# A change to a kernel

A Trainium2 kernel in Tile for eight cores. Each change is traced through the code before it is run; then its result is given, and at the end why.

## The reference

~~~python
import jax, jax.numpy as jnp
from jax import lax
import numpy as np
D_MODEL = 2048
BATCH = 1
SEQ = 256
DEPTH = 1
CHUNK = 64
GLA_HEADS = 4
GLA_V = D_MODEL // 2
GLA_DV = GLA_V // GLA_HEADS
GLA_DK = GLA_DV // 2
GLA_QK = GLA_HEADS * GLA_DK
GLA_LOWRANK = 16
GLA_TAU = 16.0
CONV_WIDTH = D_MODEL // 2
CONV_K = 3
D_FF = 11 * D_MODEL // 4
EPS = 1e-6
SPLITS = (GLA_QK, GLA_QK, GLA_V, GLA_V, GLA_LOWRANK,
          CONV_WIDTH, CONV_WIDTH, CONV_WIDTH, D_MODEL, D_MODEL)
N_IN = sum(SPLITS)
kernel_name = "hybrid_gla_shortconv_convffn_adaln"
def rmsnorm(x, g):
    xf = x.astype(jnp.float32)
    y = xf * lax.rsqrt(jnp.mean(xf * xf, axis=-1, keepdims=True) + EPS)
    return (y * g.astype(jnp.float32)).astype(x.dtype)
def causal_dwconv(x, w):
    k = w.shape[0]
    s = x.shape[1]
    xp = jnp.pad(x, ((0, 0), (k - 1, 0), (0, 0)))
    y = w[0] * xp[:, 0:s]
    for i in range(1, k):
        y = y + w[i] * xp[:, i:i + s]
    return y
def gla_chunked(q, k, v, log_a):
    b, s, h, dk = q.shape
    dv = v.shape[-1]
    nc = s // CHUNK
    def to_chunks(t):
        return t.reshape(b, nc, CHUNK, h, t.shape[-1]).transpose(1, 0, 3, 2, 4)
    def step(state, inp):
        q_c, k_c, v_c, a_c = inp
        cum = jnp.cumsum(a_c, axis=2)
        cum_end = cum[:, :, -1:, :]
        k_dec = k_c * jnp.exp(cum_end - cum)
        state = (jnp.exp(cum_end[:, :, 0, :])[..., None] * state
                 + jnp.einsum('bhld,bhle->bhde', k_dec, v_c))
        o_c = jnp.einsum('bhld,bhde->bhle', q_c, state)
        return state, o_c
    s0 = jnp.zeros((b, h, dk, dv), jnp.float32)
    _, o = lax.scan(step, s0, (to_chunks(q), to_chunks(k), to_chunks(v), to_chunks(log_a)))
    return o.transpose(1, 0, 3, 2, 4).reshape(b, s, h, dv)
def token_mixer(h, w_in, w_a2, b_a2, gla_norm_g, w_out_gla, conv_mix_w, w_out_conv, w_o):
    bsz, s, _ = h.shape
    split_idx = [int(i) for i in np.cumsum(SPLITS)[:-1]]
    q, k, v, r, lr, cb, cc, cx, ga, gb = jnp.split(h @ w_in, split_idx, axis=-1)
    log_a = jax.nn.log_sigmoid((lr @ w_a2 + b_a2).astype(jnp.float32)) / GLA_TAU
    heads = lambda t, d: t.astype(jnp.float32).reshape(bsz, s, GLA_HEADS, d)
    o = gla_chunked(heads(q, GLA_DK) * (GLA_DK ** -0.5), heads(k, GLA_DK),
                    heads(v, GLA_DV), heads(log_a, GLA_DK))
    o = rmsnorm(o, gla_norm_g).astype(h.dtype).reshape(bsz, s, GLA_V)
    y_a = (o * jax.nn.silu(r)) @ w_out_gla
    y_b = (cb * causal_dwconv(cc * cx, conv_mix_w)) @ w_out_conv
    m = jax.nn.sigmoid(ga) * y_a + jax.nn.sigmoid(gb) * y_b
    return m @ w_o
def channel_mixer(h, w_up, ffn_conv_w, w_down):
    gate, up = jnp.split(h @ w_up, 2, axis=-1)
    return (jax.nn.gelu(causal_dwconv(gate, ffn_conv_w)) * up) @ w_down
def setup_float32(seed: int = 0) -> dict:
    key = jax.random.key(0)
    ks = jax.random.split(key, 16)
    nrm = lambda k, shape, scale: jax.random.normal(k, shape, jnp.float32) * scale
    return {
        "x": nrm(ks[0], (BATCH, SEQ, D_MODEL), 1.0),
        "c": nrm(ks[1], (BATCH, D_MODEL), 1.0),
        "w_ada": nrm(ks[2], (DEPTH, D_MODEL, 6 * D_MODEL), 0.5 * D_MODEL ** -0.5),
        "b_ada": nrm(ks[3], (DEPTH, 6 * D_MODEL), 0.01),
        "norm_g": 1.0 + nrm(ks[4], (DEPTH, 4, D_MODEL), 0.05),
        "w_in": nrm(ks[5], (DEPTH, D_MODEL, N_IN), D_MODEL ** -0.5),
        "w_a2": nrm(ks[6], (DEPTH, GLA_LOWRANK, GLA_QK), GLA_LOWRANK ** -0.5),
        "b_a2": nrm(ks[7], (DEPTH, GLA_QK), 0.1),
        "gla_norm_g": 1.0 + nrm(ks[8], (DEPTH, GLA_DV), 0.05),
        "w_out_gla": nrm(ks[9], (DEPTH, GLA_V, D_MODEL), GLA_V ** -0.5),
        "conv_mix_w": nrm(ks[10], (DEPTH, CONV_K, CONV_WIDTH), 0.5),
        "w_out_conv": nrm(ks[11], (DEPTH, CONV_WIDTH, D_MODEL), CONV_WIDTH ** -0.5),
        "w_o": nrm(ks[12], (DEPTH, D_MODEL, D_MODEL), D_MODEL ** -0.5),
        "w_up": nrm(ks[13], (DEPTH, D_MODEL, 2 * D_FF), D_MODEL ** -0.5),
        "ffn_conv_w": nrm(ks[14], (DEPTH, CONV_K, D_FF), 0.5),
        "w_down": nrm(ks[15], (DEPTH, D_FF, D_MODEL), D_FF ** -0.5),
    }
def reference_float32(x, c, w_ada, b_ada, norm_g, w_in, w_a2, b_a2, gla_norm_g, w_out_gla,
              conv_mix_w, w_out_conv, w_o, w_up, ffn_conv_w, w_down):
    for l in range(DEPTH):
        mod = jax.nn.silu(c) @ w_ada[l] + b_ada[l]
        sh1, sc1, g1, sh2, sc2, g2 = [t[:, None, :] for t in jnp.split(mod, 6, axis=-1)]
        h = rmsnorm(x, norm_g[l, 0]) * (1.0 + sc1) + sh1
        y = token_mixer(h, w_in[l], w_a2[l], b_a2[l], gla_norm_g[l], w_out_gla[l],
                        conv_mix_w[l], w_out_conv[l], w_o[l])
        x = x + g1 * rmsnorm(y, norm_g[l, 1])
        h = rmsnorm(x, norm_g[l, 2]) * (1.0 + sc2) + sh2
        y = channel_mixer(h, w_up[l], ffn_conv_w[l], w_down[l])
        x = x + g2 * rmsnorm(y, norm_g[l, 3])
    return x
_drawn_inputs = setup_float32
def setup_float32(seed=0):
    import zlib
    import numpy as np
    out = dict(_drawn_inputs(seed))
    spreads = {}
    factors = {'b_ada': 3.39, 'b_a2': 7.13, 'gla_norm_g': 7.474}
    for name, (base, spread) in spreads.items():
        noise = np.random.default_rng([zlib.crc32(name.encode()), seed]).standard_normal(out[name].shape)
        drawn = base * np.exp(spread * noise) if base else spread * noise
        out[name] = __import__('jax').numpy.asarray(drawn.astype(out[name].dtype))
    for name, factor in factors.items():
        out[name] = (out[name] * factor).astype(out[name].dtype)
    return out
def setup_inputs():
    return {k: jnp.asarray(v).astype(jnp.bfloat16) for k, v in setup_float32(0).items()}
def reference(**inputs):
    out = reference_float32(**{k: v.astype(jnp.float32) for k, v in inputs.items()})
    return jax.tree.map(lambda v: v.astype(jnp.bfloat16), out)
~~~

## The kernel

This version passes the check below. Parts that the changes do not touch are left out, as marked.

~~~python
import numpy as np
import ml_dtypes
from concourse import bass, mybir
from concourse.expressions import smax
AF = mybir.ActivationFunctionType
OP = mybir.AluOpType
BF = mybir.dt.bfloat16
F32 = mybir.dt.float32
ET = mybir.EngineType
EIGHT = ("core_a", "core_b", "hbm")
G = [list(range(8))]
EPS = 1e-6
QS = 128.0 ** -0.25
# ... lines 14 to 29 left out
def kernel(tc, ins, outs):
    nc = tc.nc
    out = outs[0]
    V, A, P, T, SP = nc.vector, nc.scalar, nc.gpsimd, nc.tensor, nc.sync
# ... lines 34 to 40 left out
    pid = SP.partition_id()
    t4 = smax(pid - 4, 0)
    j4 = pid % 4
    c4 = pid // 4
# ... lines 45 to 49 left out
    def load(o, i, depth=4, after=None):
        d = SP.dma_start(out=o, in_=i)
        if len(loads) >= depth:
            tc.add_manual_dep(d.ins, loads[-depth].ins.name, DEP, reason="in flight")
        if after is not None:
            tc.add_manual_dep(d.ins, after.ins.name, DEP, reason="yield to an exchange")
        loads.append(d)
        return d
    wada = ins["w_ada"][0].rearrange("(t p) n -> p t n", p=128)
    win = ins["w_in"][0].rearrange("(t p) n -> p t n", p=128)
# ... lines 60 to 65 left out
    H = (0, 1)
# ... lines 67 to 72 left out
    ):
        cst = sb.tile([128, 393], BF, name="cst")
# ... lines 75 to 77 left out
        msk = sb.tile([128, 2], F32, name="msk")
        wa2 = sb.tile([17, 128], BF, name="wa2")
        ones = sb.tile([128, 128], BF, name="ones")
        epsT = sb.tile([128, 1], F32, name="epsT")
        ident = cst[:, 0:128]
# ... lines 83 to 85 left out
        A.dma_start(out=Q[:], in_=ins["c"][0].rearrange("(r p) -> r p", p=128))
        A.dma_start(out=cst[:], in_=cst_d[:])
        A.preload_act_table_set("natural_log_exp_and_others")
        bada = ins["b_ada"][0].rearrange("(j n) -> j n", j=6)
        P.dma_start(out=P6[3:9, 0:256], in_=bada[:, bass.ds(pp * 256, 256)])
        P.dma_start(out=P6[13:17, 0:256], in_=ins["norm_g"][0][:, bass.ds(pp * 256, 256)])
        P.dma_start(out=P6[9:12, 0:256], in_=ins["conv_mix_w"][0][:, bass.ds(tp_ * 256, 256)])
        P.dma_start(out=P6[12:13, 0:256], in_=ins["gla_norm_g"][:, :])
        P.dma_start(out=P6[0:3, :], in_=ins["ffn_conv_w"][0])
        P.dma_start(out=msk[:], in_=msk_d[bass.ds(pp, 1)].rearrange("a p m -> (a p) m"))
        P.dma_start(out=wa2[0:16, :], in_=ins["w_a2"][0][:, bass.ds(jp * 128, 128)])
        P.dma_start(out=wa2[16:17, :], in_=ins["b_a2"][:, bass.ds(jp * 128, 128)])
        P.dma_start(out=btt[:], in_=btt_d[:])
        xt = [sb.tile([128, 2048], BF, name=f"xt{h}", tag=f"xt{h}") for h in H]
        ada1 = sb.tile([128, 16, 2, 256], BF, name="ada1", tag="ada")
        wlr = sb.tile([128, 16, 16], BF, name="wlr")
# ... lines 102 to 104 left out
        wz2, wz3, wz1, wga, wgb = wza[:, :, 0], wza[:, :, 1], wzb[:, :, 0], wzb[:, :, 1], wzc
        wout = sb.tile([128, 2, 8, 256], BF, name="wout", tag="wout")
        wob = sb.tile([128, 2, 2048], BF, name="wob", tag="wob")
        xsb = sb.tile([128, 2, 256], BF, name="xsb")
        for h in H:
            for q in range(2):
                load(xt[h][64 * q : 64 * q + 64, :], x[128 * h + 64 * q : 128 * h + 64 * q + 64, :])
        for k in range(0, 16, 4):
            for j in range(2):
# ... lines 114 to 130 stand in the diff
        def params():
            pt = acc.tile([128, 6, 18], BF, name="pt", tag="acc")
            for b in range(6):
                w = 128 if b < 5 else 64
                T.transpose(pt[0:w, b, 0:17], P6[:, 128 * b : 128 * b + w], ident[0:17, 0:17])
# ... lines 136 to 142 stand in the diff
        mg3 = sb.tile([128, 256], F32, name="mg3")
        og_all = [sb.tile([128, 8, 2, 128], BF, name=f"oga{h}", tag=f"oga{h}") for h in H]
        ypt = [sb.tile([128, 2048], BF, name=f"ypt{h}") for h in H]
        yr = [sb.tile([128, 2048], BF, name=f"yr{h}", tag=f"yr{h}") for h in H]
        h2g = [sb.tile([128, 8, 2, 128], BF, name=f"h2g{h}") for h in H]
        ypt2 = ypt
        def ag(c, sem, dst, src, pat="R p f -> S p R f", **kw):
            inc = c.remote_dma_broadcast_einops(dst, src, remote_sem=sem, repeat=pat, **kw)
            c.wait_inc(sem, inc, acquire=[dst])
        def a2a(c, sem, dst, src):
            inc = c.remote_dma_broadcast_einops(dst, src, remote_sem=sem, rearrange="R (S t) f -> S (R t) f")
            c.wait_inc(sem, inc, acquire=[dst])
        def warm(n):
            wj = gsp.tile([128, 128], F32, name="wj", tag="gs")
            for _ in range(n):
                T.matmul(wj[:], ident, ident, start=True, stop=True)
        def fold(src, name):
            yp = acc.tile([128, 256], F32, name=f"yp{name}", tag="acc")
            for b in range(8):
                T.matmul(yp[:], cst[:, 265 - b : 393 - b], src[:, 256 * b : 256 * b + 256], start=b == 0, stop=b == 7)
            return yp
        hT = sb.tile([128, 16, 256], BF, name="hT", tag="hT")
        def xstat(h):
# ... lines 166 to 169 left out
            V.scalar_tensor_tensor(junk[:, 1, :], xt[h][:, 1024:2048], 1.0, xt[h][:, 1024:2048], OP.mult, OP.mult, accum_out=rx[:, 1:2])
            V.tensor_tensor(r[:], rx[:, 0:1], rx[:, 1:2], OP.add)
            A.activation(r[:], r[:], AF.Ln, scale=1.0 / 2048, bias=epsT[:])
            A.activation(r[:], r[:], AF.Exp, scale=-0.5)
            return r
        def xscale(h, r):
            V.tensor_scalar(xt[h][:], xt[h][:], r[:], None, OP.mult)
        def xpose(h, q):
            tp = acc.tile([128, 4, 128], F32, name="tp", tag="acc")
            for b in range(4):
                c = 512 * q + 128 * b
                T.matmul(tp[:, b, :], xt[h][:, c : c + 128], ident, start=True, stop=True)
# ... lines 182 to 204 stand in the diff
            shared_outs=[mg1[:]],
            sems=1,
        ) as cc:
            sems = list(cc.sems)
            def matvec(dst, wt):
                for m in range(2):
                    for k in range(16):
                        T.matmul(dst[:, m : m + 1], wt[:, k, 128 * m : 128 * m + 128], sc[:, k], start=k == 0, stop=k == 15)
            mo1 = sb.tile([128, 2, 2], F32, name="mo1")
            bc1 = sb.tile([128, 2], F32, name="bc1")
            V.tensor_scalar(bc1[:], pT[:, 0:2, 4], 1.0, None, OP.add)
            for m in range(2):
                mo1d = V.tensor_scalar(mo1[:, 1, m : m + 1], mp[1][m][:], bc1[:, m : m + 1], pT[:, m, 13:14], OP.add, OP.mult)
                A.activation(mo1[:, 0, m : m + 1], mp[0][m][:], AF.Identity, bias=pT[:, m, 3:4])
            ag(cc, sems[0], mg1[:], mo1[:].rearrange("p j m -> p (j m)"))
            xpose(1, 2)
            xpose(1, 3)
            warm(14)
        with tc.collective(
            replica_groups=G,
            shared_outs=[mg2[:], mgb[:], og_all[0][:], og_all[1][:], yr[0][:], yr[1][:], h2g[0][:], h2g[1][:]],
# ... lines 226 to 260 stand in the diff
            def proj2(wt, name):
                zp = acc.tile([128, 2, 256], F32, name=name, tag="acc")
                for m in range(2):
                    proj(zp[:, m, :], wt, 128 * m)
                return zp
            z1 = sb.tile([128, 2, 256], BF, name="z1")
            z2 = sb.tile([128, 2, 256], BF, name="z2")
            ece = sb.tile([128, 4], F32, name="ece")
            kd = sb.tile([128, 2, 128], BF, name="kd")
            vt = sb.tile([128, 2, 2, 128], BF, name="vt")
            st = sb.tile([128, 4, 256], F32, name="st", tag="st")
            stb = sb.tile([128, 4, 256], BF, name="stb")
            u = sb.tile([128, 2, 258], BF, name="u")
            V.memset(u[:, :, 0:2], 0.0)
            sr = sb.tile([128, 2, 256], BF, name="sr")
            cv = sb.tile([128, 2, 256], F32, name="cv")
# ... lines 277 to 359 stand in the diff
                sp_ = gsp.tile([128, 256], F32, name="sp_", tag="gs")
                T.matmul(sp_[:], kd[p, h, :], vt[p, h].rearrange("p m d -> p (m d)"), start=True, stop=True)
                if q == 0:
                    V.tensor_copy(st[:, q, :], sp_[:])
# ... lines 364 to 376 stand in the diff
                    T.matmul(ssp[:], ones[:], sq[:, m, :], start=m == 0, stop=m == 1)
                A.activation(ro[:, 0, :], ssp[:], AF.Ln, scale=1.0 / 256, bias=epsT[:])
                A.activation(ro[:], ro[:], AF.Exp, scale=-0.5)
                for h in H:
                    hc = hcs[h]
# ... lines 382 to 406 stand in the diff
                for i in range(2):
                    yab = acc.tile([128, 2, 128], F32, name="yab", tag="acc")
                    for m in range(2):
                        for k in range(8):
                            T.matmul(yab[:, m, :], wout[:, i, k, 128 * m : 128 * m + 128], og_all[h][:, 4 * i + k // 2, k % 2, :], start=k == 0, stop=k == 7)
                    V.tensor_tensor(sg[:, i, :, hc], sg[:, i, :, hc], yab[:], OP.mult)
                V.tensor_tensor(mT[h][:], sg[:, 0, :, hc], sg[:, 1, :, hc], OP.add)
            def mixb(h, hooks={}):
                for n in range(4):
                    wp = acc.tile([128, 512], F32, name="wp", tag="acc")
                    for k in range(2):
                        T.matmul(wp[:], mT[h][:, k, :], wob[:, k, 512 * n : 512 * n + 512], start=k == 0, stop=k == 1)
                    if n % 2:
                        V.tensor_copy(ypt[h][:, 512 * n : 512 * n + 512], wp[:])
                    else:
                        A.copy(ypt[h][:, 512 * n : 512 * n + 512], wp[:])
                    if n in hooks:
                        hooks[n]()
                a2a(cc, sems[4 + h], yr[h][:], ypt[h][:])
            x1 = [sb.tile([128, 256], F32, name=f"x1{h}") for h in H]
            def mida(h):
                yp = fold(yr[h], f"y{h}")
# ... lines 429 to 437 stand in the diff
                T.matmul(sp[:], btt[:], ss[:], start=True, stop=True)
# ... lines 439 to 448 stand in the diff
                A.activation(junk[:], x1[h][:], AF.Square, accum_out=ss[:])
                S["x", h] = ss
            def midt(h):
                S["r2", h] = rs2(S["x", h], f"x{h}")
            def midc(h):
                h2 = sb.tile([128, 256], BF, name=f"h2{h}")
                V.tensor_scalar(h2[:], x1[h][:], S["r2", h][:], None, OP.mult)
                tp = trp.tile([128, 2, 128], F32, name="h2p", tag="tr")
                for m in range(2):
                    T.matmul(tp[:, m, :], h2[:, 128 * m : 128 * m + 128], ident, start=True, stop=True)
                h2t = sb.tile([128, 2, 128], BF, name=f"h2t{h}")
                V.tensor_copy(h2t[:].rearrange("p m (b t) -> p m b t", b=8), tp[:].rearrange("p m (t b) -> p m b t", b=8))
                S["h2t", h] = h2t
            def rows(src, n, name):
                hi = sb.tile([128, n, 16], BF, name=f"hi{name}")
                lo = sb.tile([128, n, 16], BF, name=f"lo{name}")
                bc = src.to_broadcast([128, n, 16])
                V.tensor_copy(hi[:], bc)
                V.tensor_tensor(lo[:], bc, hi[:], OP.subtract)
                def go():
                    rp = gsp.tile([16, n, 128], F32, name=f"rp{name}", tag="gs")
                    for i in range(n):
                        T.matmul(rp[:, i, :], hi[:, i, :], ident, start=True, stop=False)
                        T.matmul(rp[:, i, :], lo[:, i, :], ident, start=False, stop=True)
# ... lines 473 to 477 left out
            wug = sb.tile([128, 16, 448], BF, name="wug", tag="zb")
            wuu = sb.tile([128, 16, 448], BF, name="wuu", tag="zc")
            for g in range(2):
                for k in range(0, 16, 4):
                    load(wu0[:, k : k + 4, g, :], wup[:, k : k + 4, bass.ds(pid * 704 + 5632 * g, 256)], depth=3)
            for g, t in enumerate((wug, wuu)):
                for k in range(0, 16, 2):
# ... lines 485 to 505 stand in the diff
            V.scalar_tensor_tensor(m2b[:, 1, :], pT[:, 0:2, 7], 1.0, mpb[:, 1, :], OP.add, OP.add)
# ... lines 507 to 512 stand in the diff
            ada3 = sb.tile([128, 16, 256], BF, name="ada3", tag="wout")
            for k in range(0, 16, 4):
                load(ada3[:, k : k + 4, :], wada[:, k : k + 4, bass.ds(pid * 256 + 5 * 2048, 256)], depth=4)
            wda = sb.tile([128, 6, 1024], BF, name="wda", tag="ada")
            wdc = sb.tile([128, 6, 512], BF, name="wdc", tag="adab")
            wdd = sb.tile([128, 6, 512], BF, name="wdd", tag="wob")
            wdload(0, wda, 0)
            wdload(1, wda, 512)
            wdload(2, wdc, 0)
            wdload(3, wdd, 0)
# ... lines 523 to 529 stand in the diff
            fw = pT
            h2mt = sb.tile([128, 16, 256], BF, name="h2m", tag="hT")
            h2m = [h2mt[:, :, 128 * h : 128 * h + 128] for h in H]
            def modulate(h):
                for k in range(16):
# ... lines 535 to 544 stand in the diff
            def upf(f, h):
                gu = acc.tile([128, 2, 128], F32, name="gu", tag="acc")
                w = 128
                if f < 2:
                    up(gu[:, 0, :], wu0[:, :, 0], 128 * f, h)
                    up(gu[:, 1, :], wu0[:, :, 1], 128 * f, h)
# ... lines 551 to 555 left out
                else:
                    w = 64
                    up(gu[:, 0, :], wt[:].rearrange("p k g f -> p k (g f)"), 0, h)
                    ug = gu[64:128, 0, :]
                A.copy(gs[0:w, f, 2 + 128 * h : 130 + 128 * h], gu[0:w, 0, :])
                cf = sb.tile([128, 128], F32, name="cf", tag="cf", bufs=3)
                A.activation(cf[0:w], gu[0:w, 0, :], AF.Copy, scale=fw[0:w, f, 2:3])
                o = 128 * h
                V.scalar_tensor_tensor(cf[0:w], gs[0:w, f, o + 1 : o + 129], fw[0:w, f, 1:2], cf[0:w], OP.mult, OP.add)
# ... lines 565 to 577 left out
            def fina(h):
                yp = fold(yr2[h], f"z{h}")
                S["z", h] = yp
                junk = sb.tile([128, 256], BF, name="junk2", tag="junk2")
                ss = sb.tile([128, 1], F32, name=f"ssz{h}")
                A.activation(junk[:], yp[:], AF.Square, accum_out=ss[:])
                t2 = sb.tile([128, 256], F32, name=f"t2{h}", tag=f"t1{h}")
                V.tensor_tensor(t2[:], yp[:], mg3[:], OP.mult)
                S["fin", h] = ss, t2
            def finb(h):
                ss, t2 = S["fin", h]
                r = sb.tile([128, 1], F32, name=f"rz{h}")
                sp = gsp.tile([128, 1], F32, name=f"spz{h}", tag="gs")
                T.matmul(sp[:], btt[:], ss[:], start=True, stop=True)
                A.activation(r[:], sp[:], AF.Ln, scale=1.0 / 2048, bias=epsT[:])
                A.activation(r[:], r[:], AF.Exp, scale=-0.5)
                of = sb.tile([128, 256], BF, name=f"of{h}")
                V.scalar_tensor_tensor(of[:], t2[:], r[:], x1[h][:], OP.mult, OP.add)
                S["of", h] = of
            def finc(h):
# ... lines 598 to 611 stand in the diff
            modulate(1)
            wt = sb.tile([128, 16, 2, 64], BF, name="wt")
            P.tensor_copy(wt[:, :, 0, :], wug[:, :, 384:448])
            P.tensor_copy(wt[:, :, 1, :], wuu[:, :, 384:448])
            for h in H:
                P.memset(aT[h][64:128, 5, :], 0.0)
            for t in (wda, wdc, wdd):
                P.memset(t[64:128, 5, :], 0.0)
# ... lines 620 to 623 left out
        ofg = [sb.tile([128, 2048], BF, name=f"ofg{h}", tag=f"oga{h}") for h in H]
        yr2 = [sb.tile([128, 2048], BF, name=f"yrb{h}", tag=f"xt{h}") for h in H]
        with tc.collective(
            replica_groups=G,
            shared_outs=[mg3[:], yr2[0][:], yr2[1][:], ofg[0][:], ofg[1][:]],
            sems=5,
        ) as cc:
            sems = list(cc.sems)
# ... lines 632 to 640 left out
            ag(cc, sems[0], mg3[:], moc[:].rearrange("t n f -> t (n f)"), "R t f -> S (t R) f")
# ... lines 642 to 646 left out
            a2a(cc, sems[1], yr2[0][:], ypt2[0][:])
# ... lines 648 to 657 left out
            a2a(cc, sems[2], yr2[1][:], ypt2[1][:])
# ... lines 659 to 662 left out
~~~

## The check

Each version is built for the chip and then run in the instruction-level simulator with its race detector on. The run must end, and the outputs must be finite and agree with the reference within bounds. A version can fail by a data race, a semaphore race, a deadlock, NaN or inf, wrong values, a read of memory that it has not written, or a refusal by the build. The simulator fills memory that was never written with NaN and refuses most reads of bytes that still belong to an earlier tile. Tile gives a tile its slot at its first write; tiles of one tag take their slots in the order in which the code first writes them, while other ready work may be reordered; a deadlock over slots is found when the kernel is built. The race detector takes semaphore waits and drains, with what follows from them, as order. Queue order serves between TensorE's matmuls and transposes, except in the row-tile case below; on another engine it does not order a compute instruction's write after an earlier compute instruction's read, whatever the distance. It also counts as data races, when nothing orders them, two engines on one PSUM bank and 32-partition quadrant, reads included; two matmuls from different row tiles of one tiling mode into one bank and quadrant; and two Pool instructions in which different Q7 cores both read or both write the same 16 partitions, the cores being counted from each operand's start partition. A wait on an engine's compute instruction covers its earlier compute instructions. Most reads of SBUF or PSUM bytes last written under another tensor's name are refused, padding included.

## Change 1, to the kernel above

~~~diff
--- before.py
+++ after.py
@@ -114,17 +114,19 @@
                 load(ada1[:, k : k + 4, j, :], wada[:, k : k + 4, bass.ds(pid * 256 + j * 2048, 256)])
         def winload(t, off, after=None):
             for k in range(0, 16, 4):
-                load(t[:, k : k + 4, :], win[:, k : k + 4, bass.ds(off, 256)], after=after if k > 8 else None)
+                load(t[:, k : k + 4, :], win[:, k : k + 4, bass.ds(off, 256)])
         qt = trp.tile([128, 16], BF, name="qt", tag="tr")
         T.transpose(qt[:], Q[:], ident[0:16, 0:16])
         cT = sb.tile([128, 16], F32, name="cT")
-        V.tensor_copy(cT[:], qt[:])
         ec = sb.tile([128, 16], F32, name="ec")
-        A.activation(ec[:], cT[:], AF.Exp, scale=-1.0)
-        V.tensor_scalar(ec[:], ec[:], 1.0, None, OP.add)
-        V.reciprocal(ec[:], ec[:])
         sc = sb.tile([128, 16, 1], BF, name="sc")
-        V.tensor_tensor(sc[:, :, 0], cT[:], ec[:], OP.mult)
+        dg = sb.tile([128, 2, 3, 128], BF, name="dg")
+        def silu_c():
+            V.tensor_copy(cT[:], qt[:])
+            A.activation(ec[:], cT[:], AF.Exp, scale=-1.0)
+            V.tensor_scalar(ec[:], ec[:], 1.0, None, OP.add)
+            V.reciprocal(ec[:], ec[:])
+            V.tensor_tensor(sc[:, :, 0], cT[:], ec[:], OP.mult)
         pT = sb.tile([128, 6, 17], F32, name="pT")
         gm = sb.tile([128, 2], F32, name="gm")
         cw = sb.tile([128, 2, 3], F32, name="cw")
@@ -136,7 +138,7 @@
             V.tensor_copy(pT[:, 0:5, :], pt[:, 0:5, 0:17])
             V.tensor_copy(pT[0:64, 5, :], pt[0:64, 5, 0:17])
             V.tensor_scalar(gm[:], pT[:, 0:2, 12], msk[:, 0:1], None, OP.mult)
-            V.tensor_scalar(cw[:], pT[:, 0:2, 9:12], msk[:, 1:2], 1.0 / QS, OP.mult, OP.mult)
+            V.tensor_scalar(cw[:], pT[:, 0:2, 9:12], msk[:, 1:2], None, OP.mult)
         mg1 = sb.tile([128, 8, 4], F32, name="mg1")
         mg2 = sb.tile([128, 256], F32, name="mg2")
         mgb = sb.tile([128, 8, 4], F32, name="mgb")
@@ -182,23 +184,25 @@
             eng = A.copy if q % 2 else V.tensor_copy
             eng(hT[:, 4 * q : 4 * q + 4, 128 * h : 128 * h + 128], tp[:])
         r0 = xstat(0)
+        silu_c()
+        xscale(0, r0)
         r1 = xstat(1)
-        xscale(0, r0)
         xscale(1, r1)
-        for q in range(4):
-            xpose(0, q)
-        params()
         mp = [[(gsp, trp)[j].tile([128, 1], F32, name="mp1", tag=("gs", "tr")[j]) for m in range(2)] for j in range(2)]
         def mv1(g):
             for k in range(4 * g, 4 * g + 4):
                 for j in range(2):
                     for m in range(2):
-                        T.matmul(mp[j][m][:], ada1[:, k, j, 128 * m : 128 * m + 128], sc[:, k], start=k == 0, stop=k == 15)
+                        mm = T.matmul(mp[j][m][:], ada1[:, k, j, 128 * m : 128 * m + 128], sc[:, k], start=k == 0, stop=k == 15)
+            return mm
         mv1(0)
+        for q in range(4):
+            xpose(0, q)
+        mv1(1)
+        params()
         xpose(1, 0)
+        mv2d = mv1(2)
         xpose(1, 1)
-        mv1(1)
-        mv1(2)
         mv1(3)
         with tc.collective(
             replica_groups=G,
@@ -226,35 +230,36 @@
             sems=8,
         ) as cc:
             sems = [None] + list(cc.sems)
-            winload(wz2, j4 * 256 + c4 * (4112 - 1024) + 1024, after=mo1d)
+            for c in (1, 0):
+                for k in (0, 8):
+                    off = j4 * 128 + t4 * 128 + (c4 * 3088 if c == 0 else c4 * (3088 + 128 - 512) + 512)
+                    if c == 0 and k == 0:
+                        load(wlr[:], win[:, :, 3072:3088], after=mo1d)
+                    load(wz1[:, k : k + 8, 128 * c : 128 * c + 128], win[:, k : k + 8, bass.ds(off, 128)])
+            winload(wz2, j4 * 256 + c4 * (4112 - 1024) + 1024)
             winload(wz3, j4 * 256 + c4 * (5136 - 2048) + 2048)
-            load(wlr[:], win[:, :, 3072:3088])
-            for k in (0, 8):
-                load(wz1[:, k : k + 8, 0:128], win[:, k : k + 8, bass.ds(j4 * 128 + t4 * 128 + c4 * 3088, 128)])
-            for k in (0, 8):
-                load(wz1[:, k : k + 8, 128:256], win[:, k : k + 8, bass.ds(j4 * 128 + t4 * 128 + c4 * (3088 + 128 - 512) + 512, 128)])
             winload(wga, pid * 256 + 6160)
             winload(wgb, pid * 256 + 8208)
             for i, w in enumerate((wog, woc)):
                 for k in (0, 4):
                     load(wout[:, i, k : k + 4, :], w[:, k : k + 4, :])
-            for k in range(2):
-                for n in range(2):
+            for n in range(2):
+                for k in range(2):
                     load(wob[:, k, 1024 * n : 1024 * n + 1024], wo[:, k, 1024 * n : 1024 * n + 1024])
-            for h in H:
-                load(xsb[:, h, :], x[bass.ds(pid * 16 + h * 128, 16), :].rearrange("t (b f) -> (t b) f", b=8))
             ada2 = sb.tile([128, 16, 2, 256], BF, name="ada2", tag="ada")
             ada2b = sb.tile([128, 16, 256], BF, name="ada2b", tag="adab")
             ad2 = [ada2[:, :, 0], ada2[:, :, 1], ada2b]
             for j in range(3):
                 for k in range(0, 16, 4):
                     load(ad2[j][:, k : k + 4, :], wada[:, k : k + 4, bass.ds(pid * 256 + (j + 2) * 2048, 256)])
+                for h in H if j == 0 else ():
+                    load(xsb[:, h, :], x[bass.ds(pid * 16 + h * 128, 16), :].rearrange("t (b f) -> (t b) f", b=8))
             for k in range(16):
                 a_s, b_s = mg1[:, k // 2, 2 + k % 2 : 3 + k % 2], mg1[:, k // 2, k % 2 : k % 2 + 1]
-                if k % 8 in (1, 4, 6):
+                if k % 4 == 1:
                     A.activation(hT[:, k, :], hT[:, k, :], AF.Identity, scale=a_s, bias=b_s)
                 else:
-                    (P if k % 8 == 7 else V).tensor_scalar(hT[:, k, :], hT[:, k, :], a_s, b_s, OP.mult, OP.add)
+                    (P if k in (4, 10) else V).tensor_scalar(hT[:, k, :], hT[:, k, :], a_s, b_s, OP.mult, OP.add)
             def proj(dst, wt, c0):
                 for k in range(16):
                     T.matmul(dst, wt[:, k, c0 : c0 + 128], hT[:, k, :], start=k == 0, stop=k == 15)
@@ -277,83 +282,77 @@
             sg = sb.tile([128, 2, 2, 256], F32, name="sg")
             lrT = sb.tile([17, 256], BF, name="lrT")
             V.memset(lrT[:], 1.0)
+            for m in range(2):
+                for d in range(3):
+                    V.tensor_scalar(dg[:, m, d, :], ident, cw[:, m, d : d + 1], None, OP.mult)
             S = {}
             def sigmoid(t):
                 A.activation(t, t, AF.Ln, bias=1.0)
                 A.activation(t, t, AF.Exp, scale=-1.0)
-            zp = proj2(wz2, "z2p")
-            A.copy(z2[:], zp[:])
-            z3p = acc.tile([128, 2, 256], F32, name="z3p", tag="acc")
-            proj(z3p[:, 0, :], wz3, 0)
-            vtp = trp.tile([128, 2, 2, 128], F32, name="vtp", tag="tr")
-            for h in H:
-                for m in range(2):
-                    T.matmul(vtp[:, h, m, :], z2[:, m, 128 * h : 128 * h + 128], ident, start=True, stop=True)
-            V.tensor_copy(vt[:], vtp[:])
-            proj(z3p[:, 1, :], wz3, 128)
             er = sb.tile([128, 2, 256], F32, name="er")
-            A.activation(er[:], z3p[:], AF.Exp, scale=-1.0)
             lrs = sb.tile([128, 2, 16], BF, name="lrs")
+            la1 = sb.tile([128, 2, 128], F32, name="la1")
+            la = sb.tile([128, 2, 128], BF, name="la")
+            zn = sb.tile([128, 2, 128], F32, name="zn")
+            dec = sb.tile([128, 2, 128], BF, name="dec")
+            sq = sb.tile([128, 2, 256], BF, name="sq")
+            og = sb.tile([128, 2, 256], F32, name="og")
+            ro = sb.tile([128, 1, 256], F32, name="ro")
+            ogb = sb.tile([128, 2, 256], BF, name="ogb")
+            hcs = [slice(0, 128), slice(128, 256)]
+            def projs(dst, wt, c0, steps={}, cols=slice(0, 256)):
+                for k in range(16):
+                    T.matmul(dst, wt[:, k, c0 : c0 + 128], hT[:, k, cols], start=k == 0, stop=k == 15)
+                    for f in steps.get(k, ()):
+                        f()
+            z1p = acc.tile([128, 2, 256], F32, name="z1p", tag="acc")
+            ktp = trp.tile([128, 2, 128], F32, name="ktp", tag="tr")
+            projs(z1p[:, 1, :], wz1, 128)
+            A.activation(z1[:, 1, :], z1p[:, 1, :], AF.Copy, scale=QS)
             for h in H:
                 lrp = gsp.tile([128, 16], F32, name="lrp", tag="gs")
                 for k in range(16):
                     T.matmul(lrp[:], hT[:, k, 128 * h : 128 * h + 128], wlr[:, k, :], start=k == 0, stop=k == 15)
                 V.tensor_copy(lrs[:, h, :], lrp[:])
-            V.tensor_tensor(u[:, :, 2:258], z2[:], z3p[:], OP.mult)
-            def conv(m):
-                V.tensor_scalar(cv[:, m, :], u[:, m, 2:258], cw[:, m, 2:3], None, OP.mult)
-                V.scalar_tensor_tensor(cv[:, m, :], u[:, m, 1:257], cw[:, m, 1:2], cv[:, m, :], OP.mult, OP.add)
-                V.scalar_tensor_tensor(cv[:, m, :], u[:, m, 0:256], cw[:, m, 0:1], cv[:, m, :], OP.mult, OP.add)
-            def srm(m):
-                V.scalar_tensor_tensor(sr[:, m, :], z3p[:, m, :], gm[:, m : m + 1], er[:, m, :], OP.mult, OP.mult)
-            z1p = acc.tile([128, 2, 256], F32, name="z1p", tag="acc")
-            lp = gsp.tile([16, 2, 128], F32, name="lp", tag="gs")
-            zz = gsp.tile([128, 2, 128], F32, name="zz", tag="gs")
-            sf = gsp.tile([128, 260], F32, name="sf", tag="gs")
-            la1 = sb.tile([128, 2, 128], F32, name="la1")
-            la = sb.tile([128, 2, 128], BF, name="la")
-            zn = sb.tile([128, 2, 128], F32, name="zn")
-            for k in range(16):
-                T.matmul(z1p[:, 0, :], wz1[:, k, 0:128], hT[:, k, :], start=k == 0, stop=k == 15)
-                if k == 4:
-                    for h in H:
-                        T.matmul(lp[:, h, :], lrs[:, h, :], ident, start=True, stop=True)
-                    V.tensor_copy(lrT[0:16, :], lp[:].rearrange("p h t -> p (h t)"))
-                if k == 10:
-                    for h in H:
-                        T.matmul(zz[:, h, :], lrT[:, 128 * h : 128 * h + 128], wa2[:], start=True, stop=True)
-            V.tensor_scalar(zn[:], zz[:], 0.0, None, OP.min)
-            V.scalar_tensor_tensor(la1[:], zn[:], 2.0, zz[:], OP.mult, OP.subtract)
-            A.activation(la1[:], la1[:], AF.Exp)
-            A.activation(la1[:], la1[:], AF.Ln, bias=1.0)
-            sigmoid(er[:])
-            conv(0)
-            V.tensor_tensor(la[:], zn[:], la1[:], OP.subtract)
-            conv(1)
-            for k in range(16):
-                T.matmul(z1p[:, 1, :], wz1[:, k, 128:256], hT[:, k, :], start=k == 0, stop=k == 15)
-                if k == 12:
-                    T.matmul(sf[:, 0:256], cst[:, 128:256], la[:].rearrange("p h d -> p (h d)"), start=True, stop=True)
-                    for h in H:
-                        T.matmul(sf[:, 256 + 2 * h : 258 + 2 * h], la[:, h, :], cst[:, 256:258], start=True, stop=True)
-            dec = sb.tile([128, 2, 128], BF, name="dec")
-            A.activation(dec[:], sf[:, 0:256].rearrange("p (h d) -> p h d", h=2), AF.Exp)
-            A.activation(ece[:], sf[:, 256:260], AF.Exp)
-            V.tensor_scalar(z1[:, 1, :], z1p[:, 1, :], QS, None, OP.mult)
-            A.activation(z1[:, 0, :], z1p[:, 0, :], AF.Copy, scale=QS)
-            gpa = acc.tile([128, 2, 256], F32, name="gpa", tag="acc")
-            gpb = acc.tile([128, 2, 256], F32, name="gpb", tag="acc")
-            op = acc.tile([128, 2, 256], F32, name="op", tag="acc")
-            ktp = trp.tile([128, 2, 128], F32, name="ktp", tag="tr")
-            sq = sb.tile([128, 2, 256], BF, name="sq")
-            og = sb.tile([128, 2, 256], F32, name="og")
-            ro = sb.tile([128, 1, 256], F32, name="ro")
-            ogb = sb.tile([128, 2, 256], BF, name="ogb")
-            hcs = [slice(0, 128), slice(128, 256)]
-            def s_kt():
+            def s_lp():
+                lp = gsp.tile([16, 2, 128], F32, name="lp", tag="gs")
+                for h in H:
+                    T.matmul(lp[:, h, :], lrs[:, h, :], ident, start=True, stop=True)
+                V.tensor_copy(lrT[0:16, :], lp[:].rearrange("p h t -> p (h t)"))
+            def s_zz():
+                zz = gsp.tile([128, 2, 128], F32, name="zz", tag="gs")
+                for h in H:
+                    T.matmul(zz[:, h, :], lrT[:, 128 * h : 128 * h + 128], wa2[:], start=True, stop=True)
+                V.tensor_scalar(zn[:], zz[:], 0.0, None, OP.min)
+                V.scalar_tensor_tensor(la1[:], zn[:], 2.0, zz[:], OP.mult, OP.subtract)
+                A.activation(la1[:], la1[:], AF.Exp)
+                A.activation(la1[:], la1[:], AF.Ln, bias=1.0)
+                V.tensor_tensor(la[:], zn[:], la1[:], OP.subtract)
+            def s_ktp():
                 for h in H:
                     T.matmul(ktp[:, h, :], z1[:, 1, 128 * h : 128 * h + 128], ident, start=True, stop=True)
+            def s_sf():
+                sf = gsp.tile([128, 260], F32, name="sf", tag="gs")
+                T.matmul(sf[:, 0:256], cst[:, 128:256], la[:].rearrange("p h d -> p (h d)"), start=True, stop=True)
+                for h in H:
+                    T.matmul(sf[:, 256 + 2 * h : 258 + 2 * h], la[:, h, :], cst[:, 256:258], start=True, stop=True)
+                A.activation(dec[:], sf[:, 0:256].rearrange("p (h d) -> p h d", h=2), AF.Exp)
+                A.activation(ece[:], sf[:, 256:260], AF.Exp)
                 V.tensor_tensor(kd[:], ktp[:], dec[:], OP.mult)
+            projs(z1p[:, 0, :], wz1, 0, {5: [s_lp], 11: [s_zz], 13: [s_ktp]})
+            A.activation(z1[:, 0, :], z1p[:, 0, :], AF.Copy, scale=QS)
+            z2p = acc.tile([128, 2, 256], F32, name="z2p", tag="acc")
+            projs(z2p[:, 0, :], wz2, 0)
+            A.copy(z2[:, 0, :], z2p[:, 0, :])
+            projs(z2p[:, 1, :], wz2, 128, {3: [s_sf]})
+            A.copy(z2[:, 1, :], z2p[:, 1, :])
+            vtp = trp.tile([128, 2, 2, 128], F32, name="vtp", tag="tr")
+            def s_vt():
+                for h in H:
+                    for m in range(2):
+                        T.matmul(vtp[:, h, m, :], z2[:, m, 128 * h : 128 * h + 128], ident, start=True, stop=True)
+                V.tensor_copy(vt[:, 0], vtp[:, 0])
+                A.copy(vt[:, 1], vtp[:, 1])
             def s_state(q):
                 h, c = q // 2, q % 2
                 p = slice(64 * c, 64 * c + 64)
@@ -364,13 +363,31 @@
                 else:
                     V.scalar_tensor_tensor(st[:, q, :], st[:, q - 1, :], ece[:, q : q + 1], sp_[:], OP.mult, OP.add)
                 A.copy(stb[:, q, :], st[:, q, :])
+            z3p = acc.tile([128, 2, 256], F32, name="z3p", tag="acc")
+            op = acc.tile([128, 2, 256], F32, name="op", tag="acc")
             def s_op(q):
                 for m in range(2):
                     T.matmul(op[:, m, 64 * q : 64 * q + 64], stb[:, q, 128 * m : 128 * m + 128], z1[:, 0, 64 * q : 64 * q + 64], start=True, stop=True)
+            projs(z3p[:, 0, :], wz3, 0, {5: [s_vt], 13: [lambda: s_state(0), lambda: s_state(1)]})
+            def s_er(m):
+                A.activation(er[:, m, :], z3p[:, m, :], AF.Exp, scale=-1.0)
+                sigmoid(er[:, m, :])
+            def s_sr(m):
+                V.scalar_tensor_tensor(sr[:, m, :], z3p[:, m, :], gm[:, m : m + 1], er[:, m, :], OP.mult, OP.mult)
+            projs(z3p[:, 1, :], wz3, 128, {3: [lambda: s_state(2)], 6: [lambda: s_state(3), lambda: s_er(0)], 9: [lambda: s_op(0), lambda: s_op(1)]})
+            s_er(1)
+            s_sr(0)
+            V.tensor_tensor(u[:, :, 2:258], z2[:], z3p[:], OP.mult)
+            s_sr(1)
+            def s_conv():
+                cvp = trp.tile([128, 2, 256], F32, name="cvp", tag="tr")
+                for m in range(2):
+                    for d in range(3):
+                        T.matmul(cvp[:, m, :], dg[:, m, d, :], u[:, m, d : d + 256], start=d == 0, stop=d == 2)
+                V.scalar_tensor_tensor(cv[:], cvp[:], 1.0 / QS, z1[:], OP.mult, OP.mult)
             def s_sq():
                 A.activation(sq[:], op[:], AF.Square)
                 V.tensor_tensor(og[:], op[:], sr[:], OP.mult)
-                V.tensor_tensor(cv[:], cv[:], z1[:], OP.mult)
             def s_ss():
                 ssp = gsp.tile([128, 256], F32, name="ssp", tag="gs")
                 for m in range(2):
@@ -382,25 +399,19 @@
                     V.tensor_tensor(og[:, :, hc], og[:, :, hc], ro[:, :, hc].to_broadcast([128, 2, 128]), OP.mult)
                     V.tensor_tensor(ogb[:, :, hc], og[:, :, hc], cv[:, :, hc], OP.add)
                     ag(cc, sems[1 + h], og_all[h][:], ogb[:, :, hc], "R p b t -> S p R b t")
-            steps = {
-                (0, 0, 3): [s_kt],
-                (0, 0, 8): [lambda: s_state(0), lambda: s_state(1)],
-                (0, 0, 15): [lambda: s_state(2)],
-                (0, 1, 2): [lambda: s_state(3), lambda: srm(0), lambda: srm(1)],
-                (0, 1, 5): [lambda: s_op(0), lambda: s_op(1)],
-                (0, 1, 10): [lambda: s_op(2), lambda: s_op(3), s_sq],
-                (1, 0, 3): [s_ss],
-            }
-            for g, (gp, wg) in enumerate(((gpa, wga), (gpb, wgb))):
-                for m in range(2):
-                    for k in range(16):
-                        T.matmul(gp[:, m, :], wg[:, k, 128 * m : 128 * m + 128], hT[:, k, :], start=k == 0, stop=k == 15)
-                        for f in steps.get((g, m, k), ()):
-                            f()
+            gpa = acc.tile([128, 2, 256], F32, name="gpa", tag="acc")
+            gpb = acc.tile([128, 2, 256], F32, name="gpb", tag="acc")
+            projs(gpa[:, 0, :], wga, 0, {0: [lambda: s_op(2), lambda: s_op(3), s_sq], 9: [s_conv], 12: [s_ss]})
+            projs(gpa[:, 1, :], wga, 128)
             A.activation(sg[:, 0], gpa[:], AF.Exp, scale=-1.0)
             sigmoid(sg[:, 0])
-            A.activation(sg[:, 1], gpb[:], AF.Exp, scale=-1.0)
-            sigmoid(sg[:, 1])
+            def gate_b(h):
+                A.activation(sg[:, 1, :, hcs[h]], gpb[:, :, hcs[h]], AF.Exp, scale=-1.0)
+                sigmoid(sg[:, 1, :, hcs[h]])
+            for m in range(2):
+                projs(gpb[:, m, 0:128], wgb, 128 * m, cols=hcs[0])
+            gate_b(0)
+            projs(gpb[:, 0, 128:256], wgb, 0, cols=hcs[1])
             mT = [sb.tile([128, 2, 128], BF, name=f"mT{h}") for h in H]
             def mixa(h):
                 hc = hcs[h]
@@ -429,9 +440,7 @@
                 junk = sb.tile([128, 256], BF, name="junk2", tag="junk2")
                 ss = sb.tile([128, 1], F32, name=f"ssy{h}")
                 A.activation(junk[:], yp[:], AF.Square, accum_out=ss[:])
-                t1 = sb.tile([128, 256], F32, name=f"t1{h}", tag=f"t1{h}")
-                V.tensor_tensor(t1[:], yp[:], mg2[:], OP.mult)
-                S["m", h] = ss, t1
+                S["m", h] = ss, yp
             def rs2(ss, name):
                 r = sb.tile([128, 1], F32, name=f"r{name}")
                 sp = gsp.tile([128, 1], F32, name=f"sp{name}", tag="gs")
@@ -439,10 +448,11 @@
                 A.activation(r[:], sp[:], AF.Ln, scale=1.0 / 2048, bias=epsT[:])
                 A.activation(r[:], r[:], AF.Exp, scale=-0.5)
                 return r
+            def midq(h):
+                S["r", h] = rs2(S["m", h][0], f"y{h}")
             def midr(h):
-                ss, t1 = S["m", h]
-                r = rs2(ss, f"y{h}")
-                V.scalar_tensor_tensor(x1[h][:], t1[:], r[:], xsb[:, h, :], OP.mult, OP.add)
+                V.scalar_tensor_tensor(x1[h][:], S["m", h][1][:], S["r", h][:], mg2[:], OP.mult, OP.mult)
+                V.tensor_tensor(x1[h][:], x1[h][:], xsb[:, h, :], OP.add)
             def mids(h):
                 junk = sb.tile([128, 256], BF, name="junk2", tag="junk2")
                 ss = sb.tile([128, 1], F32, name=f"ssx{h}")
@@ -485,21 +495,24 @@
                     load(t[:, k : k + 2, :], wup[:, k : k + 2, bass.ds(pid * 704 + 5632 * g + 256, 448)], depth=3 + g)
             mpa = gsp.tile([128, 2], F32, name="mpa", tag="gs")
             m2a = sb.tile([128, 2, 1], F32, name="m2a")
-            warm(18)
             mixa(0)
+            projs(gpb[:, 1, 128:256], wgb, 128, cols=hcs[1])
+            gate_b(1)
+            mixb(0)
+            mixa(1)
             matvec(mpa, ad2[0])
             V.tensor_tensor(m2a[:, :, 0], mpa[:], pT[:, 0:2, 5], OP.add)
             V.tensor_tensor(m2a[:, :, 0], m2a[:, :, 0], pT[:, 0:2, 14], OP.mult)
             ra = rows(m2a[:], 2, "a")
-            mixb(0)
+            mixb(1)
             moa = ra()
             ag(cc, sems[3], mg2[:], moa[:].rearrange("t n f -> t (n f)"), "R t f -> S (t R) f")
-            mixa(1)
+            mida(0)
+            midq(0)
             mpb = gsp.tile([128, 2, 2], F32, name="mpb", tag="gs")
             matvec(mpb[:, 0], ad2[1])
-            warm(4)
-            mida(0)
-            mixb(1, {1: lambda: midr(0), 3: lambda: mids(0)})
+            midr(0)
+            mids(0)
             matvec(mpb[:, 1], ad2[2])
             m2b = sb.tile([128, 2, 2], F32, name="m2b")
             V.tensor_tensor(m2b[:, 0, :], mpb[:, 0, :], pT[:, 0:2, 6], OP.add)
@@ -507,6 +520,7 @@
             V.tensor_tensor(m2b[:, 1, :], m2b[:, 1, :], pT[:, 0:2, 15], OP.mult)
             ag(cc, sems[6], mgb[:], m2b[:].rearrange("p j m -> p (j m)"))
             midt(0)
+            mida(1)
             def wdload(n, t, c):
                 load(t[:, 0:5, c : c + 512], wdn[0:640, 512 * n : 512 * n + 512].rearrange("(t p) n -> p t n", p=128), depth=4)
                 load(t[0:64, 5, c : c + 512], wdn[640:704, 512 * n : 512 * n + 512], depth=4)
@@ -523,7 +537,12 @@
             wd = [wda[:, :, 0:512], wda[:, :, 512:1024], wdc[:], wdd[:]]
             midc(0)
             ag(cc, sems[7], h2g[0][:], S["h2t", 0][:], "R p m f -> S p R m f")
-            warm(8)
+            midq(1)
+            midr(1)
+            mids(1)
+            midt(1)
+            midc(1)
+            ag(cc, sems[8], h2g[1][:], S["h2t", 1][:], "R p m f -> S p R m f")
             gs = sb.tile([128, 6, 258], BF, name="gs")
             V.memset(gs[:, :, 0:2], 0.0)
             aT = [sb.tile([128, 6, 128], BF, name=f"aT{h}") for h in H]
@@ -535,10 +554,10 @@
                     src = h2g[h][:, :, k % 2, 16 * (k // 2) : 16 * (k // 2) + 16]
                     a_s, b_s = mgb[:, k // 2, 2 + k % 2 : 3 + k % 2], mgb[:, k // 2, k % 2 : k % 2 + 1]
                     dst = h2m[h][:, k, :].rearrange("p (r t) -> p r t", r=8)
-                    if k % 8 in (1, 4, 6):
+                    if k % 4 == 1:
                         A.activation(dst, src, AF.Identity, scale=a_s, bias=b_s)
                     else:
-                        (P if k % 8 == 7 else V).tensor_scalar(dst, src, a_s, b_s, OP.mult, OP.add)
+                        (P if k in (4, 10) else V).tensor_scalar(dst, src, a_s, b_s, OP.mult, OP.add)
             def up(dst, wt, col, h):
                 for k in range(16):
                     T.matmul(dst, wt[:, k, col : col + 128], h2m[h][:, k, :], start=k == 0, stop=k == 15)
@@ -598,14 +617,6 @@
                 ag(cc, sems[3 + h], ofg[h][:], S["of", h][:], "R (t b) f -> S (R t) (b f)", sizes={"b": 8})
                 for q in range(2):
                     SP.dma_start(out=out[0, 128 * h : 128 * h + 128, 1024 * q : 1024 * q + 1024], in_=ofg[h][:, 1024 * q : 1024 * q + 1024])
-            mida(1)
-            warm(10)
-            midr(1)
-            mids(1)
-            warm(10)
-            midt(1)
-            midc(1)
-            ag(cc, sems[8], h2g[1][:], S["h2t", 1][:], "R p m f -> S p R m f")
             modulate(0)
             upf(0, 0)
             upf(1, 0)
~~~

### Trace

1. The hunks in order.
- `winload` drops `after`; the silu of `c` becomes `silu_c()`; new tile `dg` [128,2,3,128] BF, 1536 bytes a partition.
- `cw` loses `1.0 / QS`.
- `silu_c`, `xscale`, `xpose`, `mv1` and `params` are reordered; `mv1` returns `mm`.
- Loads of `wlr`, `wz1`, `wz2`, `wz3`, `wob` and `xsb` are reordered; the affine on `hT` moves rows between engines.
- The projection block is rewritten: `z1p`, `z2p`, `z3p`, `op`, `gpa`, `gpb` (tag acc); `ktp`, `vtp`, `cvp` (tr); `lrp`, `lp`, `zz`, `sf`, `sp_`, `ssp` (gs). The convolution moves to TensorE through `dg`.
- `gpb` is projected and gated by halves, its last quarter after `mixa(0)`.
- `mida` keeps `yp` in PSUM; `midr` splits in two; `midq` is new.
- The tail order `mixb`, `mixa`, `matvec`, `mida` changes; `midq(1)` to `ag(... sems[8] ...)` moves up; several `warm` calls go.
- `modulate` shifts engines.

2. Prologue. Could `mv1(0)` read `sc` unwritten? `silu_c()` runs before it in the code and ends in `V.tensor_tensor(sc[:, :, 0], cT[:], ec[:], OP.mult)`. `mp` holds two gs and two tr tiles, and `qt` also has tag tr. Its only reader is `V.tensor_copy(cT[:], qt[:])`, which depends on no `mp` tile, so the slot frees. The first writes, at k=0, go mp[0][0], mp[0][1], mp[1][0], mp[1][1]: four tiles, so interleaved accumulation shares no bank. `xpose` and `params` between them use acc. `pT` and `cw` are written in `params`, before `bc1` and before `dg`. `mv2d` has no printed reader. Closed.

3. Loads. For c=1 the offset is `j4*128 + t4*128 + c4*(3088+128-512) + 512` into columns 128:256; for c=0 it is `c4*3088` into 0:128. Both equal the removed formulas. `wlr` depends on `mo1d`, bound in the first collective. `wob` covers the same four (k, n) blocks; `xsb` loads at j=0, both h, before `midr`.

4. Affine. k=1,5,9,13 go to ScalarE, 4 and 10 to Pool, ten to VectorE: 16 rows once each. Both Pool instructions start at partition 0 in SBUF, so each Q7 core keeps its own 16 partitions. `modulate` has the same split.

5. Projections, PSUM. Each of `z1p`, `z2p`, `z3p` is 2 x 256 x 4 = 2048 bytes, one bank. Does `start` on the second half spoil the first? By the Trainium skill's PSUM page the first matmul clears bits, not data, over the bank; the first half finished at k=15, so its data stay. At k=6 of z3p half 1, `s_er(0)` reads half 0 with a group open. Matmul k=7 is later in code on the same tile, and Tile orders two engines on one bank of a tensor. The bits are untouched by the ScalarE read, so k=7 still accumulates. The same ordering covers `vtp`, read by VectorE for h=0 and by ScalarE for h=1.

6. Projections, data. `lrs` is written before `s_lp` (k=5), `lrT` before `s_zz` (k=11), `z1[:,1]` before `s_ktp` (k=13), `la` before `s_sf` (z2p half 1, k=3), which writes `dec`, `ece` and `kd`. `z2` is complete before `s_vt` (z3p half 0, k=5); states 0 and 1 follow at k=13, state 2 at k=3 and state 3 at k=6 of half 1; op 0,1 at k=9 and op 2,3 at gpa k=0, then `s_sq`. `sr` halves precede `s_sq` in the code. The gs tiles run lrp, lrp, lp, zz, sf, sp_ four times, ssp, each read by its own consumer before a later one needs the slot. States 0 and 1 use row tiles 0 and 64 but write separate `sp_` tiles. No cycle.

7. Convolution. `dg[:, m, d]` is ident times `cw[:, m, d:d+1]`; ident is symmetric, so `dg.T @ u[:, m, d:d+256]` is w[d] times the shifted row. For d=0 it reads columns 0:256 and for d=2 2:258, as the removed `conv` did. `1.0 / QS` now multiplies `cvp` once, with `z1`. Does bf16 `dg` lose digits? `conv_mix_w` arrives as bf16 and is only multiplied by `msk`; the contents of `msk_d` are left out, but at worst one bf16 rounding results. `cvp` is 2048 bytes, one PSUM input beside SBUF `z1`: legal. `u` columns 0:2 are memset and 2:258 written before k=9 of gpa.

8. `gpb` by halves. Groups: m=0 and m=1 of columns 0:128, then `gate_b(0)`, then m=0 of 128:256, `mixa(0)`, m=1 of 128:256, `gate_b(1)`. Each group is closed before the next `start` in that bank. `mixa(0)` reads `sg` columns 0:128 only; `mixa(1)` comes after `gate_b(1)`. acc tiles `yab` take other slots while `gpb` lives.

9. Slot of `wuu`. `wgb` is `wzc`; its allocation is left out, and tag zc may be shared with `wuu`, whose loads stand before `projs(gpb[:, 1, 128:256], wgb, 128, cols=hcs[1])`. If so, does a load overwrite weights still to be read, or deadlock? A slot is released only after all accessors of the old tile, this projection included, so no overwrite occurs. A cycle would need the projection to depend on a `wuu` load. It needs `hT`, `wgb` and `gate_b(0)`'s read of the bank; even in TensorE code order, `mixa(0)` before it needs `wout`, `og_all` and `sg`, all issued before `wuu`. Loads chained behind `wuu` (`ada3`, `wda`) feed only later work. The load waits while the ready matmuls proceed. No cycle.

10. Other shared tags: `ada3` (wout) comes after `mixa(1)`; `wdd` (wob) after `mixb(1)`; `wda` and `wdc` after all three `matvec` calls; `h2mt` (hT) after the last `projs`. Every old reader precedes the new writer in code.

11. Middle. `midr` computes yp * r * mg2, then adds `xsb`: the removed algebra in another order, with one PSUM input. `yp` is read by ScalarE and VectorE on one bank, which Tile orders. `mpb` holds one gs slot until `m2b`; `midq(0)` precedes its first write and `midt(0)` follows its readers. `ag(mg2)` precedes `midr(0)`, and the `yr` exchanges precede `mida`. Semaphores 1 to 8 are each used once; all cores send in the same order, each send before its wait. The removed `warm` calls carried no reader.

12. Space grows by 1536 bytes for `dg`; tag t1 keeps its user `t2`. The total cannot be formed from the printed lines.

13. Forecast: no step ends in a fault. The riskiest access is the late read of `wgb` against the `wuu` load, closed by release after all accessors and by the absence of a path from that load to the projection. Residual doubt lies in the scheduler's handling of that slot and in the left-out lines. A pass is expected.

Verdict before the run: it passes the check (chance of passing: 81 in 100).

### Result

The version passed the check.

## Why change 1 passed

A near version gave wrong values:

~~~text
AssertionError: relative error 5.992876e-02 > 2e-2
assert 0.05992876029225916 < 0.02
~~~

From that version to this one (the hunks that bear on the fault; 8 others are left out):

~~~diff
--- before.py
+++ after.py
@@ -233,7 +233,7 @@
             for c in (1, 0):
                 for k in (0, 8):
-                    off = j4 * 128 + (t4 * 128 + c4 * 3088 if c == 0 else c4 * (3088 + 128 - 512) + 512)
+                    off = j4 * 128 + t4 * 128 + (c4 * 3088 if c == 0 else c4 * (3088 + 128 - 512) + 512)
                     if c == 0 and k == 0:
-                        load(wlr[:], win[:, :, 3072:3088], after=mv2d)
+                        load(wlr[:], win[:, :, 3072:3088], after=mo1d)
                     load(wz1[:, k : k + 8, 128 * c : 128 * c + 128], win[:, k : k + 8, bass.ds(off, 128)])
             winload(wz2, j4 * 256 + c4 * (4112 - 1024) + 1024)
~~~

The easiest place to break was the rewritten `wz1` load, where one `off` expression serves both column halves. The passing line, `off = j4 * 128 + t4 * 128 + (c4 * 3088 if c == 0 else c4 * (3088 + 128 - 512) + 512)`, keeps `t4 * 128` outside the conditional, so both halves get it, as in the two removed loads.

The near version has `j4 * 128 + (t4 * 128 + c4 * 3088 if c == 0 else ...)`. Python's conditional takes all of `t4 * 128 + c4 * 3088` as its first arm, so the c=1 half loses `t4 * 128`. `t4` is `smax(pid - 4, 0)`, so only cores 5, 6 and 7 change. On core 5 the right columns start at 3344 for c=0 and at 128 + 128 + 2704 + 512 = 3472 for c=1. The near version starts c=1 at 3344 too, so both halves hold the same `cb` columns. On core 6 it loads 3472 instead of 3728, and on core 7 3600 instead of 3984.

All these bytes are in bounds and finite, so `z1[:, 1, :]` is merely wrong in the convolution product, which fits a finite `relative error 5.992876e-02 > 2e-2`. The message names no line. The deciding rule is the code's own column layout, from `SPLITS`, with Python's precedence.

The trace in hindsight. The forecast was right. Step 3 decided it: it wrote out the c=1 offset with `t4*128` in it and matched both halves with the removed formulas, which is exactly what the near version breaks. No step's conclusion is false, but step 3 gives the c=0 offset as `c4*3088` alone: the full offset, in the code and in the removed load, is `j4 * 128 + t4 * 128 + c4 * 3088`. The pass settles, for this simulator run, the doubts over the `wuu` load against the late read of `wgb` (step 9) and over space (step 12). Step 9's slot sharing, step 8's claim that `yab` takes other slots than `gpb`, and step 7's contents of `msk_d` and symmetry of `ident` rested on left-out lines. How any of this runs on a chip is not run.

To carry over. When two loads are merged under one conditional offset, write out the start column for both arms on a core where each per-core term is nonzero, here core 5, and check which terms the conditional swallows.
